# A change to a kernel

A Trainium2 kernel in Tile. Each change is traced through the code before it is run; then its result is given, and at the end why.

## The inputs

From the reference program:

~~~python
D_MODEL = 2048
BATCH = 1
SEQ = 256
DEPTH = 1
SSM_HEAD_DIM = 64
SSM_HEADS = D_MODEL // SSM_HEAD_DIM
D_SSM = SSM_HEADS * SSM_HEAD_DIM
SSM_GROUPS = 8
HEADS_PER_GROUP = SSM_HEADS // SSM_GROUPS
D_STATE = 128
CONV_WIDTH = 4
SSD_CHUNK = 128
D_XBC = D_SSM + 2 * SSM_GROUPS * D_STATE
ATT_HEAD_DIM = 128
ATT_HEADS = D_MODEL // ATT_HEAD_DIM
D_ATT = ATT_HEADS * ATT_HEAD_DIM
DILATION_PAIRS = ((128, 1), (512, 4), (2048, 16))
ATT_BLOCK = 128
D_MIX = D_SSM + D_ATT
IN_SPLITS = (D_SSM,
             D_SSM + D_XBC,
             D_SSM + D_XBC + SSM_HEADS,
             D_SSM + D_XBC + SSM_HEADS + D_ATT,
             D_SSM + D_XBC + SSM_HEADS + 2 * D_ATT)
D_IN_PROJ = D_SSM + D_XBC + SSM_HEADS + 3 * D_ATT
D_FF = 4 * D_MODEL
EPS = 1e-6
kernel_name = "hymba_ssd_dilated_swa_sqrelu"
_drawn_inputs = setup_inputs
def setup_inputs(seed: int = 0) -> dict:
    key = jax.random.key(seed)
    ks = jax.random.split(key, 16)
    L = DEPTH
    def gain(k, n):
        return 1.0 + 0.1 * jax.random.normal(k, (L, n), jnp.float32)
    dt0 = jnp.exp(jax.random.uniform(ks[5], (L, SSM_HEADS), jnp.float32,
                                     math.log(1e-3), math.log(1e-1)))
    dt_bias = dt0 + jnp.log(-jnp.expm1(-dt0))
    return {
        "x": jax.random.normal(ks[0], (BATCH, SEQ, D_MODEL), jnp.float32),
        "norm_mix_pre": gain(ks[1], D_MODEL),
        "w_in": jax.random.normal(ks[2], (L, D_MODEL, D_IN_PROJ), jnp.float32) * D_MODEL ** -0.5,
        "conv_w": jax.random.normal(ks[3], (L, CONV_WIDTH, D_XBC), jnp.float32) * CONV_WIDTH ** -0.5,
        "conv_b": 0.01 * jax.random.normal(ks[4], (L, D_XBC), jnp.float32),
        "dt_bias": dt_bias,
        "a_log": jnp.log(jax.random.uniform(ks[6], (L, SSM_HEADS), jnp.float32, 1.0, 16.0)),
        "d_skip": gain(ks[7], SSM_HEADS),
        "ssm_norm_w": gain(ks[8], D_SSM),
        "w_out": jax.random.normal(ks[9], (L, D_MIX, D_MODEL), jnp.float32) * D_MIX ** -0.5,
        "norm_mix_post": gain(ks[10], D_MODEL),
        "norm_mlp_pre": gain(ks[11], D_MODEL),
        "w_up": jax.random.normal(ks[12], (L, D_MODEL, D_FF), jnp.float32) * D_MODEL ** -0.5,
        "w_down": jax.random.normal(ks[13], (L, D_FF, D_MODEL), jnp.float32) * D_FF ** -0.5,
        "norm_mlp_post": gain(ks[14], D_MODEL),
    }
def setup_inputs(seed=0):
    import zlib
    import numpy as np
    out = dict(_drawn_inputs(seed))
    spreads = {}
    factors = {'conv_b': 5.587}
    for name, (base, spread) in spreads.items():
        noise = np.random.default_rng([zlib.crc32(name.encode()), seed]).standard_normal(out[name].shape)
        drawn = base * np.exp(spread * noise) if base else spread * noise
        out[name] = __import__('jax').numpy.asarray(drawn.astype(out[name].dtype))
    for name, factor in factors.items():
        out[name] = (out[name] * factor).astype(out[name].dtype)
    return out
~~~

## The kernel

This version passes the check below. Parts that the changes do not touch are left out, as marked.

~~~python
from collections import deque
from contextlib import ExitStack
import numpy as np
import concourse.bass as bass
import concourse.tile as tile
from concourse import mybir
from concourse._compat import with_exitstack
F32 = mybir.dt.float32
F32R = mybir.dt.float32r
BF16 = mybir.dt.bfloat16
AF = mybir.ActivationFunctionType
ALU = mybir.AluOpType
P = 128
S = 256
D = 2048
NT = S // P
NK = D // P
DSSM = 2048
NG = 8
HPG = 4
HD = 64
NST = 128
NH = 16
DH = 128
DFF = 8192
EPS = 1e-6
COL_Z = 0
COL_X = DSSM
COL_B = COL_X + DSSM
COL_C = COL_B + NG * NST
COL_DT = COL_C + NG * NST
COL_Q = COL_DT + 32
COL_K = COL_Q + NH * DH
COL_V = COL_K + NH * DH
NB = 512
KB = 2
MASKED = -1.0e30
PAIRS = ((128, 1), (512, 4), (2048, 16))
AHEAD = 1_000_000
BUFS = 5
EARLY = 5
LATE = 3
WARM = 6
STAY = 4
EIGHT = 8
FINE = 4
# ... lines 47 to 53 left out
    def ln_count(q, k):
        d = q[:, None] - k[None, :]
        n = sum(((d >= 0) & (d <= w) & (d % r == 0)).astype(np.int64) for w, r in PAIRS)
        return np.where(n > 0, np.log(np.maximum(n, 1)), MASKED)
# ... lines 58 to 61 left out
def hymba_layer(ctx: ExitStack, tc: tile.TileContext, x, norm_mix_pre, w_in, conv_w, conv_b, dt_bias, a_log,
# ... lines 63 to 65 left out
    w_in, w_out, w_up, w_down = w_in[0], w_out[0], w_up[0], w_down[0]
    xt = x[0].rearrange("(t p) d -> p t d", p=P)
    ot = out[0].rearrange("(t p) d -> p t d", p=P)
    cp = ctx.enter_context(tc.tile_pool(name="cp", bufs=1))
    edge = ctx.enter_context(tc.tile_pool(name="edge", bufs=1, side="right"))
    edge.tile([P, 120], F32, name="edge_r")
    wp = ctx.enter_context(tc.tile_pool(name="wp", bufs=1))
    pacc = ctx.enter_context(tc.tile_pool(name="pacc", bufs=6, space=bass.MemoryType.PSUM))
    psm = ctx.enter_context(tc.tile_pool(name="psm", bufs=2, space=bass.MemoryType.PSUM))
    dram = ctx.enter_context(tc.tile_pool(name="dram", bufs=1, space=bass.MemoryType.DRAM))
    qp = ctx.enter_context(tc.tile_pool(name="qp", bufs=NK // 4))
    ma = ctx.enter_context(tc.tile_pool(name="ma", bufs=4))
    us = []
    def quad(shape, dtype=F32R):
        return qp.tile(shape, dtype, name="q", tag="q")
    def oct_(pool, shape, dtype=F32R):
        return pool.tile(shape, dtype, name="m", tag="m")
    def new_u():
        us[:] = [quad([P, 4, 2, S]) for _ in range(NK // 4)]
    def u(k):
        return us[k // 4][:, k % 4]
    new_u()
    mix = [tuple(oct_(ma, [P, EIGHT, S]) for _ in range(2)) for _ in range(2)]
    def part(k):
        return *mix[k // EIGHT], k % EIGHT
    cst = cp.tile([P, consts.shape[1]], F32, name="cst")
# ... lines 92 to 96 left out
    ones = cp.tile([P, P], F32, name="ones")
    half = cp.tile([P, 16], F32, name="half")
    cp.tile([P, 80], F32, name="edge_l")
    def bank():
        return pacc.tile([P, NB], F32, name="acc")
    def psmall():
        return psm.tile([P, NB], F32, name="ps")
    def rsqrt_mean(dst, sums, n):
        m = cp.tile(list(sums.shape), F32, name="rm", bufs=2)
        nc.vector.tensor_scalar(m, sums, 1.0 / n, EPS, op0=ALU.mult, op1=ALU.add)
        nc.gpsimd.tensor_tensor(dst, m, half[:, :sums.shape[1]], op=ALU.pow)
    def split(hi, lo, src, scale=None):
        if scale is None:
            return (nc.scalar.activation(hi, src, AF.Copy),
                    nc.vector.tensor_tensor(lo, src, hi.bitcast(F32), op=ALU.subtract))
        return (nc.scalar.activation(hi, src, AF.Copy, scale=scale),
                nc.vector.scalar_tensor_tensor(lo, src, scale, hi.bitcast(F32), op0=ALU.mult, op1=ALU.subtract))
    def fetch(src, k0, c0, step=KB, into=None):
        raw = wp.tile([P, KB, NB], F32, name="raw", bufs=4) if into is None else into
        for j in range(0, KB, step):
            rs = slice((k0 + j) * P, (k0 + j + step) * P)
            nc.sync.dma_start(raw[:, j:j + step], src[rs, c0:c0 + NB].rearrange("(k p) n -> p k n", p=P))
        return raw
    def parts():
        return [wp.tile([P, KB, NB], F32R, name=n, bufs=BUFS) for n in ("hi", "lo")]
    behind = []
    def weights(src, k0, c0, fetch=fetch):
        with tc.high_priority(offset=AHEAD):
            raw = fetch(src, k0, c0)
            hi, lo = parts()
            with ExitStack() as order:
                while behind:
                    order.enter_context(tc.issue_after(behind.pop().ins))
                split(hi, lo, raw)
        return hi, lo
    waiting = deque()
    def pump(n=1):
        for _ in range(n):
            if waiting:
                work = waiting.popleft()
                if next(work, work) is not work:
                    waiting.append(work)
    def drain():
        while waiting:
            pump()
    def row_tiles(src, c0, ks, acc, acts, first=True, last=True, lag=0, at_end=None, pumps=1, fetch=fetch):
        held = {}
        n = len(ks)
        for i in range(n + lag):
# ... lines 146 to 160 left out
            pump(pumps)
    def gemm_tokens(src, c0, acts, nk, lag=0, at_end=None, pumps=1):
        acc = [bank() for _ in range(NT)]
        row_tiles(src, c0, range(nk // KB), acc, acts, True, True, lag, at_end, pumps)
        return acc
    def features():
        return [bank().rearrange("p (b s) -> p b s", b=2) for _ in range(4)]
    def products(acc, hi, lo, k0, order):
        for f, j in order:
            nc.tensor.matmul(acc[f], hi[:, j, f * P:(f + 1) * P], u(k0 + j), start=k0 + j == 0, stop=False,
                             skip_group_check=True)
        for f, j in order:
            nc.tensor.matmul(acc[f][:, 0], lo[:, j, f * P:(f + 1) * P], u(k0 + j)[:, 0], start=False,
                             stop=k0 + j == NK - 1, skip_group_check=True)
    def gemm_features(src, c0):
        acc = features()
        for k0 in range(0, NK, KB):
            hi, lo = weights(src, k0, c0)
            edges = k0 in (0, NK - KB)
            for fs in [(f,) for f in range(4)] if edges else [range(4)]:
                products(acc, hi, lo, k0, [(f, j) for f in fs for j in range(KB)])
            pump()
        return acc
    def added(dst, acc):
        with tc.high_priority(offset=AHEAD):
            for f, a in enumerate(acc):
                nc.scalar.activation(dst[:, f], a[:, 1], AF.Copy)
                nc.vector.tensor_tensor(dst[:, f], a[:, 0], dst[:, f], op=ALU.add)
    def act_u(k):
        t = us[k // 4]
        return t[:, :, 0], t[:, :, 1], k % 4
    sq1 = cp.tile([P, NT, 4], F32, name="sq1")
    rstd = cp.tile([P, NT], F32, name="rstd")
    par = cp.tile([P, P], F32, name="par")
    cw = cp.tile([P, 4, 32], F32, name="cw")
    bias_b = cp.tile([P, 32], F32, name="bias_b")
    a_b = cp.tile([P, 32], F32, name="a_b")
    skip_b = cp.tile([P, 32], F32, name="skip_b")
# ... lines 199 to 202 left out
    xp = xp_.enter_context(tc.tile_pool(name="xp", bufs=1, side="right", reuse_waits="tile"))
    xs0 = xp.tile([P, NT, D], F32, name="xs0")
    pre = xp.tile([16, P], F32, name="pre")
    rows = xp.tile([64, P], F32, name="rows")
    crow = xp.tile([P, P], F32, name="crow")
    def warm(n):
        p = psmall()
        for _ in range(n):
            nc.tensor.matmul(p[:, 0:P], ones, ones, start=True, stop=True)
    def load_x(k0):
        cs = slice(k0 * P, (k0 + KB) * P)
        nc.sync.dma_start(xs0[:, :, cs], xt[:, :, cs])
    def load_parameters():
        for r, src in enumerate((norm_mlp_pre, ssm_norm_w)):
            nc.sync.dma_start(rows[16 * r:16 * r + 16], src[0].rearrange("(k p) -> k p", p=P))
        nc.sync.dma_start(rows[32:64], conv_b[0].rearrange("(k p) -> k p", p=P))
        nc.sync.dma_start(crow, conv_w[0].rearrange("w (k p) -> (w k) p", p=P))
        nc.sync.dma_start(cst[:, P:], consts[:, P:])
        for dst, src in ((bias_b, dt_bias), (a_b, a_log), (skip_b, d_skip)):
            nc.sync.dma_start(dst, src[0].partition_broadcast(P))
    def turn_parameters():
        q = psmall()
        nc.tensor.transpose(q[:, 0:64], rows, ident[0:64, 0:64])
        nc.tensor.transpose(q[:, P:2 * P], crow, ident)
        nc.vector.tensor_copy(par[:, 16:80], q[:, 0:64])
        nc.vector.tensor_copy(cw.rearrange("p a b -> p (a b)"), q[:, P:2 * P])
    spare = [bank() for _ in range(2)]
    def turn_x(k0):
        q = [psmall() for _ in range(KB)] if k0 % (2 * KB) else spare
        for f in range(KB):
            for t in range(NT):
                ks = slice((k0 + f) * P, (k0 + f + 1) * P)
                nc.tensor.transpose(q[f][:, t * P:(t + 1) * P], xs0[:, t, ks], ident)
        return q
    def split_x(k0, q, f):
        return split(u(k0 + f)[:, 0], u(k0 + f)[:, 1], q[f][:, :S], w_pre[:, k0 + f:k0 + f + 1])
    def squares(i):
        c, t = divmod(i, NT)
        junk = xp.tile([P, NB], BF16, name="junk", bufs=2)
        nc.scalar.activation(junk, xs0[:, t, c * NB:(c + 1) * NB], AF.Square, accum_out=sq1[:, t, c:c + 1])
    def first_block():
        acc = features()
        raws = {}
        def load(k0):
            raws[k0] = fetch(w_in, k0, COL_B, step=1 if k0 < FINE else KB)
        def part(k0, hi, lo, js):
            split(hi[:, js], lo[:, js], raws[k0][:, js])
# ... lines 250 to 286 left out
    with tc.high_priority(offset=2 * AHEAD), tc.manual_schedule():
# ... lines 288 to 295 left out
    sq = cp.tile([P, NT], F32, name="sq")
    nc.vector.tensor_reduce(sq, sq1, axis=mybir.AxisListType.X, op=ALU.add)
    rsqrt_mean(rstd, sq, D)
    def over_partitions(dst, col):
        p = psmall()
        for t in range(NT):
            dg = cp.tile([P, P], F32, name="dg", bufs=2)
            nc.vector.tensor_scalar(dg, ident, col[:, t:t + 1], None, op0=ALU.mult)
            nc.tensor.matmul(p[:, t * P:(t + 1) * P], ones, dg, start=True, stop=True)
        nc.vector.tensor_copy(dst, p[:, :S])
    rbc = cp.tile([P, S], F32, name="rbc")
    over_partitions(rbc, rstd)
    rbq = cp.tile([P, S], F32, name="rbq")
    nc.vector.tensor_scalar(rbq, rbc, DH ** -0.5, None, op0=ALU.mult)
    mid = ExitStack()
    mp = mid.enter_context(tc.tile_pool(name="mp", bufs=1))
    ssd = ExitStack()
    sp1 = ssd.enter_context(tc.tile_pool(name="sp1", bufs=1, side="right", reuse_waits="tile"))
    dt = cp.tile([P, NT, 32], F32, name="dt")
    dA = cp.tile([P, NT, 32], F32, name="dA")
    acs = cp.tile([P, NT, 32], F32, name="acs")
    eacs = cp.tile([P, 32], F32, name="eacs")
    toend = cp.tile([P, 32], F32, name="toend")
    acs_d = dram.tile([32, S], F32, name="acs_d")
    def steps():
        raw = sp1.tile([P, NK, 32], F32, name="raw_dt")
        nc.scalar.dma_start(raw, w_in[:, COL_DT:COL_DT + 32].rearrange("(k p) n -> p k n", p=P))
        wdt = sp1.tile([P, NK, 64], F32R, name="wdt")
        split(wdt[:, :, 0:32], wdt[:, :, 32:64], raw)
        yield
        yield
        acc = psmall()
        for k in range(NK):
            nc.tensor.matmul(acc[:64, :S], wdt[:, k], u(k)[:, 0], start=k == 0, stop=False)
            nc.tensor.matmul(acc[:64, :S], wdt[:, k], u(k)[:, 1], start=False, stop=k == NK - 1)
        both = sp1.tile([64, S], F32, name="both")
        nc.vector.tensor_copy(both, acc[:64, :S])
        yield
        p = psmall()
        for t in range(NT):
            nc.tensor.matmul(p[:, t * 32:(t + 1) * 32], both[:, t * P:(t + 1) * P], two[:64], start=True, stop=True)
        y = sp1.tile([P, NT, 32], F32, name="dt_y")
        for t in range(NT):
            nc.vector.scalar_tensor_tensor(y[:, t], p[:, t * 32:(t + 1) * 32], rstd[:, t:t + 1], bias_b,
                                           op0=ALU.mult, op1=ALU.add)
        e = sp1.tile([P, NT, 32], F32, name="dt_e")
        nc.vector.scalar_tensor_tensor(e, y, -1.0, y, op0=ALU.mult, op1=ALU.min)
        nc.scalar.activation(e, e, AF.Exp)
        r = sp1.tile([P, NT, 32], F32, name="dt_r")
        nc.vector.tensor_scalar(r, e, 2.0, None, op0=ALU.add)
        nc.vector.reciprocal(r, r)
        s = sp1.tile([P, NT, 32], F32, name="dt_s")
        nc.vector.tensor_mul(s, e, r)
        q = sp1.tile([P, NT, 32], F32, name="dt_q")
        nc.vector.tensor_mul(q, s, s)
        h = sp1.tile([P, NT, 32], F32, name="dt_h")
# ... lines 352 to 356 left out
        ea = sp1.tile([P, 32], F32, name="dt_a")
# ... lines 358 to 364 left out
        for t in range(NT):
            nc.tensor.matmul(p[:, t * 32:(t + 1) * 32], triu, dA[:, t], start=True, stop=True)
        nc.tensor.matmul(p[:, 64:96], ones, dA[:, 0], start=True, stop=True)
        nc.vector.tensor_copy(acs.rearrange("p t h -> p (t h)"), p[:, 0:64])
        nc.scalar.activation(eacs, acs[:, 1], AF.Exp)
# ... lines 370 to 372 left out
        for t in range(NT):
            nc.tensor.matmul(p[:32, t * P:(t + 1) * P], dA[:, t], triu, start=True, stop=True)
        rowed = sp1.tile([32, S], F32, name="rowed")
        nc.vector.tensor_copy(rowed, p[:32, :S])
        nc.scalar.dma_start(acs_d, rowed)
    def conv_block(c0, ft0, acc=None):
        acc = acc or gemm_features(w_in, c0)
        dst = mp.tile([P, 4, S], F32, name="cT", bufs=5)
        for b in range(2):
            added(dst[:, 2 * b:2 * b + 2], acc[2 * b:2 * b + 2])
        for b in range(2):
            pad = sp1.tile([P, 2, S + 3], F32, name="pad", bufs=2)
            nc.gpsimd.memset(pad[:, :, 0:3], 0.0)
            nc.vector.tensor_tensor(pad[:, :, 3:], dst[:, 2 * b:2 * b + 2], rbc[:, None, :].to_broadcast([P, 2, S]),
                                    op=ALU.mult)
            for f in range(2):
                ft = ft0 + 2 * b + f
                d = dst[:, 2 * b + f]
                nc.vector.tensor_scalar(d, pad[:, f, 3:], cw[:, 3, ft:ft + 1], None, op0=ALU.mult)
                for w in (2, 1, 0):
                    nc.vector.scalar_tensor_tensor(d, pad[:, f, w:w + S], cw[:, w, ft:ft + 1], d,
                                                   op0=ALU.mult, op1=ALU.add)
                nc.scalar.activation(d, d, AF.Silu, bias=cb[:, ft:ft + 1])
        return dst
    def gate_block(c0):
        acc = gemm_tokens(w_in, c0, act_u, NK)
        dst = mp.tile([P, NT, NB], F32, name="tk", bufs=3)
        for t in range(NT):
            nc.scalar.activation(dst[:, t], acc[t], AF.Silu, scale=rstd[:, t:t + 1])
        return dst
    def ssd_group(sp, g, bT, cT, xT, z):
        hs = slice(HPG * g, HPG * (g + 1))
        bc = sp.tile([P, HPG, S], F32, name="bc")
        nc.scalar.dma_start(bc, acs_d[hs].partition_broadcast(P))
        p = psmall()
        for c in range(NT):
            cs = slice(c * P, (c + 1) * P)
            nc.tensor.matmul(p[:, cs], bT[:, cs], cT[:, cs], start=True, stop=True)
        nc.tensor.transpose(p[:, S:S + P], bT[:, 0:P], ident)
        cbm = sp.tile([P, NT, P], F32, name="cbm")
        nc.vector.tensor_tensor(cbm, p[:, :S].rearrange("p (c i) -> p c i", c=NT),
                                triu[:, None, :].to_broadcast([P, NT, P]), op=ALU.mult)
        bn = sp.tile([P, P], F32, name="bn")
        nc.vector.tensor_copy(bn, p[:, S:S + P])
# ... lines 417 to 420 left out
        xs = sp.tile([P, NT, HPG, HD], F32, name="xs")
        nc.scalar.activation(xs.rearrange("p c r d -> p c (r d)"), p, AF.Copy)
        xdt = sp.tile([P, NT, HPG, HD], F32, name="xdt")
        for c in range(NT):
            nc.vector.tensor_tensor(xdt[:, c], xs[:, c], dt[:, c, hs, None].to_broadcast([P, HPG, HD]), op=ALU.mult)
        xdd = sp.tile([P, HPG, HD], F32, name="xdd")
        nc.gpsimd.tensor_tensor(xdd, xdt[:, 0], toend[:, hs, None].to_broadcast([P, HPG, HD]), op=ALU.mult)
        for c in range(NT):
            nc.gpsimd.tensor_tensor(xs[:, c], xs[:, c], skip_b[:, hs, None].to_broadcast([P, HPG, HD]), op=ALU.mult)
        yield
        for c in range(NT):
            m = bc[:, :, c * P:(c + 1) * P]
            for r in range(HPG):
                h = HPG * g + r
                nc.vector.tensor_scalar(m[:, r], m[:, r], acs[:, c, h:h + 1], 0.0, op0=ALU.subtract, op1=ALU.min)
            nc.scalar.activation(m, m, AF.Exp)
            nc.vector.tensor_tensor(m, m, cbm[:, c, None, :].to_broadcast([P, HPG, P]), op=ALU.mult)
        p = psmall()
        nc.tensor.matmul(p[:, :S], bn, xdd.rearrange("p r d -> p (r d)"), start=True, stop=True)
        st = sp.tile([P, HPG * HD], F32, name="st")
        nc.vector.tensor_copy(st, p[:, :S])
        yield
        nc.tensor.matmul(p[:, S:], cT[:, P:], st, start=True, stop=True)
        yo = sp.tile([P, HPG, HD], F32, name="yo")
        nc.vector.tensor_tensor(yo, p[:, S:].rearrange("p (r d) -> p r d", r=HPG),
                                eacs[:, hs, None].to_broadcast([P, HPG, HD]), op=ALU.mult)
        nc.gpsimd.tensor_tensor(xs[:, 1], xs[:, 1], yo, op=ALU.add)
        p = psmall().rearrange("p (c r d) -> p c r d", c=NT, r=HPG)
        for c in range(NT):
            for r in range(HPG):
                nc.tensor.matmul(p[:, c, r], bc[:, r, c * P:(c + 1) * P], xdt[:, c, r], start=True, stop=True)
        yg = sp.tile([P, NT, HPG * HD], F32, name="yg")
        nc.vector.tensor_tensor(yg, p.rearrange("p c r d -> p c (r d)"), xs.rearrange("p c r d -> p c (r d)"),
                                op=ALU.add)
        nc.vector.tensor_tensor(yg, yg, z, op=ALU.mult)
        gs = sp.tile([P, NT], F32, name="gs")
        for c in range(NT):
            junk = sp.tile([P, HPG * HD], BF16, name="gj")
            nc.scalar.activation(junk, yg[:, c], AF.Square, accum_out=gs[:, c:c + 1])
        gr = sp.tile([P, NT], F32, name="gr")
# ... lines 461 to 474 left out
    sp = ssd.enter_context(tc.tile_pool(name="sp", bufs=2, side="right", reuse_waits="tile"))
    for hb in range(2):
        bT = conv_block(COL_B + hb * NB, 16 + 4 * hb, first if hb == 0 else None)
        if hb == 0:
            waiting.append(steps())
# ... lines 480 to 487 left out
    def attention(ap, h, qT, kT, v):
        s = psmall()
        nc.tensor.matmul(s[:, 0:P], qT[:, 0:P], kT[:, 0:P], start=True, stop=True)
        nc.tensor.matmul(s[:, P:3 * P], qT[:, P:], kT, start=True, stop=True)
        sm = ap.tile([P, 3 * P], F32, name="sm", bufs=3)
        mx = ap.tile([P, 2], F32, name="mx", bufs=3)
        den = ap.tile([P, 2], F32, name="den", bufs=3)
        spans = ((slice(0, P), m0), (slice(P, 3 * P), m1))
        for t, (cs, mk) in enumerate(spans):
            nc.vector.tensor_tensor_reduce(sm[:, cs], s[:, cs], mk, op0=ALU.add, op1=ALU.min, scale=-1.0,
                                           scalar=3.0e38, accum_out=mx[:, t:t + 1])
            nc.scalar.activation(sm[:, cs], sm[:, cs], AF.Exp, bias=mx[:, t:t + 1], scale=-1.0,
                                 accum_out=den[:, t:t + 1])
        nc.vector.reciprocal(den, den)
        for t, (cs, mk) in enumerate(spans):
            nc.vector.tensor_scalar(sm[:, cs], sm[:, cs], den[:, t:t + 1], None, op0=ALU.mult)
        yield
        p = psmall()
# ... lines 506 to 508 left out
        pT = ap.tile([P, 3 * P], F32, name="pT", bufs=3)
        nc.scalar.activation(pT, p[:, :3 * P], AF.Copy)
        yield
        o = psmall()
        nc.tensor.matmul(o[:, :S], v[:, 0], pT[:, :S], start=True, stop=False)
        nc.tensor.matmul(o[:, P:S], v[:, 1], pT[:, S:], start=False, stop=True)
        h_, l_, i = part(NH + h)
        split(h_[:, i], l_[:, i], o[:, :S])
    def queries(c0, scale):
        acc = gemm_features(w_in, c0)
        dst = mp.tile([P, 4, S], F32, name="cT", bufs=5)
        for b in range(2):
            d = dst[:, 2 * b:2 * b + 2]
            added(d, acc[2 * b:2 * b + 2])
            nc.vector.tensor_tensor(d, d, scale[:, None, :].to_broadcast([P, 2, S]), op=ALU.mult)
        return dst
    for hb in range(4):
        qT = queries(COL_Q + hb * NB, rbq)
        kT = queries(COL_K + hb * NB, rbc)
        if hb == 0:
            drain()
            ssd.close()
            mb = ctx.enter_context(tc.tile_pool(name="mb", bufs=4, side="right", reuse_waits="tile"))
            mix.extend(tuple(oct_(mb, [P, EIGHT, S]) for _ in range(2)) for _ in range(2))
            ap_ = ExitStack()
            ap = ap_.enter_context(tc.tile_pool(name="ap", bufs=2, side="right", reuse_waits="tile"))
        acc = gemm_tokens(w_in, COL_V + hb * NB, act_u, NK)
        v = mp.tile([P, NT, NB], F32, name="tk", bufs=3)
# ... lines 537 to 540 left out
    ssq = cp.tile([P, NT, 4], F32, name="ssq")
    ssh = cp.tile([P, NT, 4], F32, name="ssh")
    rm = cp.tile([P, NT], F32, name="rmix")
    rmlp = cp.tile([P, NT], F32, name="rmlp")
    rff = cp.tile([P, NT], F32, name="rff")
    def columns(n):
        return slice(n * NB, (n + 1) * NB)
    acc = [bank() for _ in range(2 * NT)]
    for k in range(EARLY):
        for b in range(2):
            row_tiles(w_out, b * NB, [k], acc[b::2], part, k == 0, False, pumps=2 if k < 2 else 1)
    assert not waiting
    ap_.close()
    mid.close()
    pp = ctx.enter_context(tc.tile_pool(name="pp", bufs=1, reuse_waits="tile"))
    turns = {"raw": 0, "hl": 0}
    def raw_tile():
        turns["raw"] += 1
        if turns["raw"] % 3:
            return wp.tile([P, KB, NB], F32, name="raw", bufs=4)
        return pp.tile([P, KB, NB], F32, name="raw_p", bufs=2)
    def hl_tiles():
        turns["hl"] += 1
        if turns["hl"] % (BUFS + 1):
            return parts()
        return [pp.tile([P, KB, NB], F32R, name=n) for n in ("hi_p", "lo_p")]
    def strip(dtype=F32):
        return pp.tile([P, NB], dtype, name="uu", tag="uu", bufs=2)
    def quarters(t):
        return t.rearrange("p (i s) -> p i s", s=P)
    class Mix:
        def __init__(self, k):
            self.k = k
        def ready(self):
            pass
        def block(self, j, t):
            h_, l_, r = part(self.k * KB + j)
            return tuple(v[:, r, t * P:(t + 1) * P] for v in (h_, l_))
        def whole(self):
            h_, l_, r = part(self.k * KB)
            return tuple(v[:, r:r + KB].bitcast(F32).rearrange("p j (t s) -> p j t s", t=NT) for v in (h_, l_))
        kept = {}
        room = []
        def two(self):
            return quad([P, 2, 2, 4, P])
        def tile(self):
            if not self.room:
                two = self.two()
                self.room.extend(two[:, i] for i in (1, 0))
            return self.room.pop()
        def source(self):
            a = strip()
            h_, l_ = self.whole()
            nc.vector.tensor_tensor(a.rearrange("p (j t s) -> p j t s", j=KB, t=NT), h_, l_, op=ALU.add)
            return quarters(a)
        def sums(self):
            if self.k not in self.kept:
                a, c = self.source(), quarters(strip())
                nc.vector.tensor_tensor(c[:, 0:2], a[:, 0::3], a[:, 1:2].to_broadcast([P, 2, P]), op=ALU.subtract)
                nc.vector.tensor_tensor(c[:, 2], a[:, 0], c[:, 1], op=ALU.add)
                nc.vector.tensor_tensor(c[:, 3], a[:, 2], c[:, 2], op=ALU.subtract)
                d = self.tile()
                split(d[:, 0], d[:, 1], c)
                self.kept[self.k] = d
            self.d = self.kept[self.k]
        def summed(self, i):
            return self.d[:, 0, i], self.d[:, 1, i]
    class Pre(Mix):
        kept = {}
        room = []
        def block(self, j, t):
            v = u(self.k * KB + j)
            return tuple(v[:, i, t * P:(t + 1) * P] for i in range(2))
        def whole(self):
            r = self.k * KB % 4
            v = us[self.k * KB // 4][:, r:r + KB].bitcast(F32)
            return tuple(v[:, :, i].rearrange("p j (t s) -> p j t s", t=NT) for i in range(2))
        def two(self):
            return oct_(ma, [P, 2, 2, 4, P])
    hid = []
    class Hidden(Mix):
        def raw(self):
            r = self.k * KB % EIGHT
            return hid[self.k * KB // EIGHT][:, r:r + KB]
        split_ = {}
        def ready(self):
            if self.k % 2 == 0 or self.k - 1 not in self.split_:
                v = quad([P, 2, 4, S])
                r = self.k // 2 * 4 % EIGHT
                split(v[:, 0], v[:, 1], hid[self.k // 2 * 4 // EIGHT][:, r:r + 4])
                self.split_[self.k // 2 * 2] = v
            self.v = self.split_[self.k // 2 * 2]
            if self.k % 2:
                del self.split_[self.k - 1]
        def block(self, j, t):
            return tuple(self.v[:, i, self.k % 2 * KB + j, t * P:(t + 1) * P] for i in range(2))
        def source(self):
            return self.raw().rearrange("p j (t s) -> p (j t) s", t=NT)
        room = []
        def sums(self):
            self.kept = {}
            super().sums()
    def aside():
        return [pp.tile([P, 3, NB], F32R, name=n) for n in ("xh", "xl")]
    class Group:
        def __init__(self, src, n, acts, by_seven):
            self.src, self.n, self.acts, self.by_seven = src, n, acts, by_seven
        def fetch(self):
            self.raw = [raw_tile() for _ in range(KB)]
            self.hl = [None, None]
            cs = slice(self.n * NB, (self.n + 2) * NB)
            for j in (1, 0) if self.by_seven else (0, 1):
                k = self.acts.k * KB + j
                nc.sync.dma_start(self.raw[j].rearrange("p b n -> p (b n)"), self.src[k * P:(k + 1) * P, cs])
        def add(self):
            if not self.by_seven:
                return
            self.x = pp.tile([P, 3, NB], F32, name="xr")
            (a0, b0), (a1, b1) = ((r[:, 0], r[:, 1]) for r in self.raw)
            e0, s, t4 = (self.x[:, i] for i in range(3))
            for dst, p, q in ((e0, a0, b0), (s, b0, b1), (b0, e0, b1), (t4, b0, a1)):
                nc.vector.tensor_tensor(dst, p, q, op=ALU.add)
        def part(self, j, tiles):
            self.hl[j] = tiles
            split(*tiles, self.raw[j])
        def divide(self):
            self.acts.ready()
            for j in (1, 0) if self.by_seven else (0, 1):
                if self.hl[j] is None:
                    self.part(j, hl_tiles())
            if self.by_seven:
                self.xhl = aside()
                split(*self.xhl, self.x)
        def plain(self, acc, first=False, last=False, ts=(0, 1), bs=(0, 1)):
            for j in range(KB):
                hi, lo = self.hl[j]
                for t in ts:
                    a_h, a_l = self.acts.block(j, t)
                    for b in bs:
                        a = acc[b + 2 * t]
                        nc.tensor.matmul(a, a_h, hi[:, b], start=first and j == 0, stop=False)
                        nc.tensor.matmul(a, a_h, lo[:, b], start=False, stop=False)
                        nc.tensor.matmul(a, a_l, hi[:, b], start=False, stop=last and j == KB - 1)
        def seven(self, acc, more, first, last):
            block, summed = self.acts.block, self.acts.summed
            (a0, e1), (a1, b1) = ([[v[:, b] for v in hl] for b in range(2)] for hl in self.hl)
            e0, s, t4 = ([v[:, i] for v in self.xhl] for i in range(3))
            for dst, (a_h, a_l), (hi, lo), own in (
                    (acc[0], block(1, 0), a1, False), (acc[1], summed(3), b1, False),
                    (more[0], block(0, 0), a0, True), (more[2], summed(2), e1, True),
                    (more[1], summed(1), e0, True), (more[3], summed(0), s, True), (acc[2], block(1, 1), t4, False)):
                nc.tensor.matmul(dst, a_h, hi, start=own and first, stop=False)
                nc.tensor.matmul(dst, a_h, lo, start=False, stop=False)
                nc.tensor.matmul(dst, a_l, hi, start=False, stop=own and last)
    groups = []
    def plan(src, n, kind, order):
        first = len(groups)
        groups.extend(Group(src, n, kind(abs(k)), by_seven) for k, by_seven in order)
        return range(first, len(groups))
    def order_of(ks, by_seven):
        return [(k, k in by_seven) for k in ks]
    at = {"fetch": 0, "add": 0, "sums": 0, "divide": 0}
    def advance(to, sums=True):
        with tc.high_priority(offset=AHEAD):
            for what, last in (("fetch", to + 2), ("divide", to), ("add", to + 1), ("sums", to + 1)):
                while at[what] <= min(last, len(groups) - 1):
                    g = groups[at[what]]
                    if what == "divide" and at["add"] == at["divide"]:
                        g.add()
                        at["add"] += 1
                    if what == "sums":
                        if g.by_seven:
                            g.acts.sums()
                    else:
                        getattr(g, what)()
                    at[what] += 1
    def run(unit, acc, more, combine=None, hooks={}, to=None, started=False):
        sevens = [i for i in unit if groups[i].by_seven]
        for i in unit[:to]:
            advance(i + 2)
            if i in sevens:
                groups[i].seven(acc, more, i == sevens[0], i == sevens[-1])
            else:
                groups[i].plain(acc, first=i == unit[0] and not started, last=i == unit[-1])
            if sevens and i == sevens[-1]:
                combine(more)
            if i - unit[0] in hooks:
                hooks[i - unit[0]]()
    def combined(r):
        def combine(more):
            u_ = strip()
            nc.scalar.activation(r[0, 0], more[0], AF.Copy)
            nc.vector.tensor_tensor(u_, r[0, 0], more[2], op=ALU.subtract)
            nc.vector.tensor_tensor(r[1, 0], more[3], u_, op=ALU.add)
            nc.vector.tensor_tensor(r[0, 1], more[1], u_, op=ALU.add)
            nc.vector.tensor_tensor(r[1, 1], more[3], r[0, 1], op=ALU.add)
        return combine
    def final(r, acc, t, b):
        nc.vector.tensor_tensor(r[t, b], acc[b + 2 * t], r[t, b], op=ALU.subtract if b else ALU.add)
    def four():
        return {(t, b): pp.tile([P, NB], F32, name="r", bufs=4) for t in range(NT) for b in range(2)}
    def squared(r, acc, t, b, n):
        nc.scalar.activation(acc[b + 2 * t], r, AF.Square, accum_out=ssq[:, t, n:n + 1])
    def weighted(r, n):
        nc.vector.tensor_mul(r, r, wpost[:, n])
    def some_of(t):
        v = cp.tile([P, 1], F32, name="some", bufs=4)
        nc.vector.tensor_scalar(v, ssq[:, t, 0:1], ssq[:, t, 1:2], D * EPS, op0=ALU.add, op1=ALU.add)
        return v
    def scale_of(dst, t, some):
        v = cp.tile([P, 1], F32, name="mean", bufs=2)
        nc.vector.tensor_scalar(v, ssq[:, t, 2:3], some, None, op0=ALU.add)
        m = cp.tile([P, 1], F32, name="mean", bufs=2)
        nc.vector.tensor_scalar(m, ssq[:, t, 3:4], v, 1.0 / D, op0=ALU.add, op1=ALU.mult)
        nc.gpsimd.tensor_tensor(dst[:, t:t + 1], m, half[:, 0:1], op=ALU.pow)
    def load_wpost(pool, src):
        w = oct_(pool, [P, 4, NB], F32)
        nc.gpsimd.dma_start(w.rearrange("p n c -> p (n c)"), src[0].partition_broadcast(P))
        return w
    wo0 = plan(w_out, 0, Mix, order_of(range(EARLY, 16), (6, 9, 12)))
    wo1 = plan(w_out, 2, Mix, order_of((0, 1, 6, 2, 4, 3, 9, 5, 12, 7, 8, 10, 11, 13, 14, 15), (6, 4, 9, 12, 8)))
    up = [plan(w_up, 2 * n, Pre,
               order_of(range(8), ()) if n == 0 else
               order_of((0, 1, 3, 2, 5, 4, 7, 6), (3, 5, 7)) if n < 7 else
               order_of((0, 1, 3, 2, 5, 4, 6, 7), (3, 5))) for n in range(8)]
    down = [plan(w_down, 2 * n, Hidden, order_of(range(32), range(4, 27, 3) if n == 0 else range(3, 25, 3)))
            for n in range(2)]
    region = tc.manual_schedule()
    region.__enter__()
    more = [psmall(), bank(), psmall(), bank()]
    r0 = four()
    def first_end():
        for t in range(NT):
            for b in range(2):
                final(r0, acc, t, b)
                squared(r0[t, b], acc, t, b, b)
        for t in range(NT):
            some[t] = some_of(t)
    some = {}
    run(wo0, acc, more, combined(r0), {len(wo0) - 1: first_end}, started=True)
    acc, more = more, acc
    r1 = {}
    h = []
    def early_loads():
        nonlocal wpost
        wpost = load_wpost(ma, norm_mix_post)
        t4 = oct_(ma, [P, 4, NB], F32)
        r1.update({(t, b): t4[:, 2 * t + b] for t in range(NT) for b in range(2)})
    def load_h(pool, src):
        for t in range(NT):
            h.append(oct_(pool, [P, D], F32))
            nc.gpsimd.dma_start(h[t], src[:, t])
    def first_weighted():
        for t in range(NT):
            for b in range(2):
                weighted(r0[t, b], b)
    wpost = None
    run(wo1, acc, more, combined(r1),
        {5: early_loads, 8: lambda: load_h(ma, xt), 9: first_weighted}, to=-LATE)
    late = wo1[-LATE:]
    hd = dram.tile([P, NT, D], F32, name="hd")
    new_u()
    def sum_up(t, n):
        r = (r0, r1)[n // 2][t, n % 2]
        nc.vector.scalar_tensor_tensor(h[t][:, columns(n)], r, rm[:, t:t + 1], h[t][:, columns(n)],
                                       op0=ALU.mult, op1=ALU.add)
    def turn(t, n):
        for f in range(4):
            k = 4 * n + f
            nc.tensor.transpose(more[n][:, f * P:(f + 1) * P], h[t][:, k * P:(k + 1) * P], ident)
    def split_turned(t, n):
        v = quarters(strip())
        for f in range(4):
            k = 4 * n + f
            nc.scalar.activation(v[:, f], more[n][:, f * P:(f + 1) * P], AF.Copy, scale=w_mlp[:, k:k + 1])
        hi, lo = (us[n][:, :, i, t * P:(t + 1) * P] for i in range(2))
        nc.vector.tensor_copy(hi, v)
        nc.vector.tensor_tensor(lo, v, hi.bitcast(F32), op=ALU.subtract)
    def square_sums(t):
        for n in range(4):
            nc.scalar.activation(strip(BF16), h[t][:, columns(n)], AF.Square, accum_out=ssh[:, t, n:n + 1])
        v = cp.tile([P, 1], F32, name="some", bufs=4)
        nc.vector.tensor_reduce(v, ssh[:, t], axis=mybir.AxisListType.X, op=ALU.add)
        m = cp.tile([P, 1], F32, name="mean", bufs=2)
        nc.vector.tensor_scalar(m, v, D * EPS, 1.0 / D, op0=ALU.add, op1=ALU.mult)
        nc.gpsimd.tensor_tensor(rmlp[:, t:t + 1], m, half[:, 0:1], op=ALU.pow)
        nc.gpsimd.dma_start(hd[:, t], h[t])
    def last_of(t, b):
        final(r1, acc, t, b)
        squared(r1[t, b], acc, t, b, 2 + b)
        if b == 0:
            weighted(r1[t, b], 2)
            return
        scale_of(rm, t, some[t])
        nc.gpsimd.tensor_mul(r1[t, b], r1[t, b], wpost[:, 3])
    lead = up[0][:LATE]
    x_, y_, z_ = (groups[i] for i in late)
    g0, g1, g2 = (groups[i] for i in lead)
    advance(late[-1])
    with tc.high_priority(offset=AHEAD):
        g0.part(0, [v[:, 0:KB] for v in aside()])
    for b in range(2):
        for g in (x_, y_, z_):
            g.plain(acc, last=g is z_, ts=(0,), bs=(b,))
        last_of(0, b)
    sum_up(0, 0)
    sum_up(0, 1)
    x_.plain(acc, ts=(1,))
    advance(lead[0])
    y_.plain(acc, ts=(1,))
# ... lines 851 to 853 left out
    with tc.high_priority(offset=AHEAD):
        g1.part(0, hl_tiles())
    split_turned(0, 0)
    z_.plain(acc, last=True, ts=(1,))
    advance(lead[1])
    split_turned(0, 1)
    g0.plain(acc, first=True, ts=(0,))
    for b in range(2):
        last_of(1, b)
    turn(0, 2)
    g1.plain(acc, ts=(0,))
# ... lines 865 to 868 left out
    with tc.high_priority(offset=AHEAD):
# ... lines 870 to 873 left out
    split_turned(0, 2)
    g0.plain(acc, first=True, ts=(1,))
    split_turned(1, 1)
    advance(lead[2])
    sum_up(1, 2)
    g1.plain(acc, ts=(1,))
# ... lines 880 to 882 left out
    g2.plain(acc, ts=(0,))
    turn(1, 3)
    split_turned(1, 2)
    g2.plain(acc, ts=(1,))
# ... lines 887 to 890 left out
    def up_end(r, acc, n):
        def end():
            for t in range(NT):
                for b in range(2):
                    if n:
                        final(r, acc, t, b)
                    nc.scalar.activation(r[t, b], r[t, b] if n else acc[b + 2 * t], AF.Relu, scale=rmlp[:, t:t + 1])
                    nc.scalar.activation(r[t, b], r[t, b], AF.Square)
            ending.append((r, acc, n))
        return end
    def turned():
        r, acc, n = ending.popleft()
        hid.append(oct_(mb if n < 4 else ma, [P, EIGHT, S], F32))
        for t in range(NT):
            for b in range(2):
                bk = acc[b + 2 * t]
                for f in range(4):
                    nc.tensor.transpose(bk[:, f * P:(f + 1) * P], r[t, b][:, f * P:(f + 1) * P], ident)
                nc.scalar.activation(hid[n][:, 4 * b:4 * b + 4, t * P:(t + 1) * P],
                                     bk.rearrange("p (f s) -> p f s", f=4), AF.Copy)
    for n in range(8):
        r = four()
        unit = up[n] if n else up[0][LATE:]
        hooks = {len(unit) - 1: up_end(r, acc, n)}
        if n:
            hooks[1] = turned
        else:
            hooks.update({i: Pre(k).sums for i, k in ((0, 3), (1, 5), (2, 7))})
        run(unit, acc, more, combined(r), hooks, started=n == 0)
        acc, more = more, acc
    r0 = four()
    run(down[0], acc, more, combined(r0), {1: turned, 31: first_end})
    acc, more = more, acc
    h.clear()
    r1.clear()
    def late_loads():
        nonlocal wpost
        wpost = load_wpost(mb, norm_mlp_post)
        t4 = oct_(mb, [P, 4, NB], F32)
        r1.update({(t, b): t4[:, 2 * t + b] for t in range(NT) for b in range(2)})
    run(down[1], acc, more, combined(r1),
        {8: late_loads, 18: lambda: load_h(mb, hd), 20: first_weighted}, to=-LATE)
    late = down[1][-LATE:]
    advance(late[-1])
    def finish(t):
        def end(b):
            final(r1, acc, t, b)
            squared(r1[t, b], acc, t, b, 2 + b)
            weighted(r1[t, b], 2 + b)
        return end
    def results(t):
        scale_of(rff, t, some[t])
        for n, cs in enumerate((slice(0, 256), slice(256, 512), *(slice(c, c + NB) for c in (512, 1024, 1536)))):
            q = max(n - 1, 0)
            r = (r0, r1)[q // 2][t, q % 2]
            nc.vector.scalar_tensor_tensor(h[t][:, cs], r[:, cs.start - q * NB:cs.stop - q * NB], rff[:, t:t + 1],
                                           h[t][:, cs], op0=ALU.mult, op1=ALU.add)
            (nc.sync, nc.scalar)[n % 2].dma_start(ot[:, t, cs], h[t][:, cs])
    for t in range(NT):
        for b in range(2):
            for i in late:
                groups[i].plain(acc, last=i == late[-1], ts=(t,), bs=(b,))
            finish(t)(b)
        results(t)
    region.__exit__(None, None, None)
_INS = ['x', 'norm_mix_pre', 'w_in', 'conv_w', 'conv_b', 'dt_bias', 'a_log', 'd_skip', 'ssm_norm_w', 'w_out',
        'norm_mix_post', 'norm_mlp_pre', 'w_up', 'w_down', 'norm_mlp_post']
def kernel(**inputs):
    import concourse.bacc as _bacc
    from concourse.bass_utils import run_bass_kernel_spmd as _run
    nc = _bacc.Bacc("TRN2", target_bir_lowering=False, num_devices=1)
    given = {name: np.ascontiguousarray(inputs[name]) for name in _INS}
    given["consts"] = constants()
    arrays, args = {}, []
    for name, a in given.items():
        arrays[f"in_{name}_dram"] = a
        args.append(nc.dram_tensor(f"in_{name}_dram", a.shape, mybir.dt.from_np(a.dtype), kind="ExternalInput").ap())
    args.append(nc.dram_tensor("out_0_dram", (1, S, D), F32, kind="ExternalOutput").ap())
# ... lines 969 to 973 left out
~~~

## The check

Each version is built for the chip and then run in the instruction-level simulator with its race detector on. The run must end, and the outputs must be finite and agree with the reference within bounds. A version can fail by a data race, a semaphore race, a deadlock, NaN or inf, wrong values, a read of memory that it has not written, or a refusal by the build. The simulator fills memory that was never written with NaN and refuses most reads of bytes that still belong to an earlier tile. Tile gives a tile its slot at its first write; tiles of one tag take their slots in the order in which the code first writes them, while other ready work may be reordered; a deadlock over slots is found when the kernel is built.

## Change 1, to the kernel above

~~~diff
--- before.py
+++ after.py
@@ -596,7 +596,7 @@
         def sums(self):
             if self.k not in self.kept:
                 a, c = self.source(), quarters(strip())
-                nc.vector.tensor_tensor(c[:, 0:2], a[:, 0::3], a[:, 1:2].to_broadcast([P, 2, P]), op=ALU.subtract)
+                nc.vector.tensor_tensor(c[:, 0:2], a[:, 1::2], a[:, 0:2], op=ALU.subtract)
                 nc.vector.tensor_tensor(c[:, 2], a[:, 0], c[:, 1], op=ALU.add)
                 nc.vector.tensor_tensor(c[:, 3], a[:, 2], c[:, 2], op=ALU.subtract)
                 d = self.tile()
@@ -652,14 +652,16 @@
             for j in (1, 0) if self.by_seven else (0, 1):
                 k = self.acts.k * KB + j
                 nc.sync.dma_start(self.raw[j].rearrange("p b n -> p (b n)"), self.src[k * P:(k + 1) * P, cs])
+            if self.by_seven:
+                nc.gpsimd.dma_start(self.raw[0][:, 1], self.src[k * P + P:(k + 2) * P, (self.n + 1) * NB:cs.stop],
+                                    accum_op=ALU.add)
         def add(self):
             if not self.by_seven:
                 return
             self.x = pp.tile([P, 3, NB], F32, name="xr")
-            (a0, b0), (a1, b1) = ((r[:, 0], r[:, 1]) for r in self.raw)
-            e0, s, t4 = (self.x[:, i] for i in range(3))
-            for dst, p, q in ((e0, a0, b0), (s, b0, b1), (b0, e0, b1), (t4, b0, a1)):
-                nc.vector.tensor_tensor(dst, p, q, op=ALU.add)
+            nc.vector.tensor_tensor(self.x[:, 0], self.raw[0][:, 1], self.raw[0][:, 0], op=ALU.subtract)
+            nc.vector.tensor_tensor(self.x[:, 1:3], self.raw[1], self.x[:, 0:1].to_broadcast([P, KB, NB]),
+                                    op=ALU.subtract)
         def part(self, j, tiles):
             self.hl[j] = tiles
             split(*tiles, self.raw[j])
@@ -668,6 +670,8 @@
             for j in (1, 0) if self.by_seven else (0, 1):
                 if self.hl[j] is None:
                     self.part(j, hl_tiles())
+                if j and self.by_seven:
+                    self.add()
             if self.by_seven:
                 self.xhl = aside()
                 split(*self.xhl, self.x)
@@ -683,12 +687,12 @@
                         nc.tensor.matmul(a, a_l, hi[:, b], start=False, stop=last and j == KB - 1)
         def seven(self, acc, more, first, last):
             block, summed = self.acts.block, self.acts.summed
-            (a0, e1), (a1, b1) = ([[v[:, b] for v in hl] for b in range(2)] for hl in self.hl)
-            e0, s, t4 = ([v[:, i] for v in self.xhl] for i in range(3))
+            (a0, s), (a1, b1) = ([[v[:, b] for v in hl] for b in range(2)] for hl in self.hl)
+            x0, x1, x2 = ([v[:, i] for v in self.xhl] for i in range(3))
             for dst, (a_h, a_l), (hi, lo), own in (
                     (acc[0], block(1, 0), a1, False), (acc[1], summed(3), b1, False),
-                    (more[0], block(0, 0), a0, True), (more[2], summed(2), e1, True),
-                    (more[1], summed(1), e0, True), (more[3], summed(0), s, True), (acc[2], block(1, 1), t4, False)):
+                    (more[0], block(0, 0), a0, True), (more[3], summed(0), s, True),
+                    (more[2], summed(2), x0, True), (more[1], summed(1), x2, True), (acc[2], block(1, 1), x1, False)):
                 nc.tensor.matmul(dst, a_h, hi, start=own and first, stop=False)
                 nc.tensor.matmul(dst, a_h, lo, start=False, stop=False)
                 nc.tensor.matmul(dst, a_l, hi, start=False, stop=own and last)
@@ -699,15 +703,12 @@
         return range(first, len(groups))
     def order_of(ks, by_seven):
         return [(k, k in by_seven) for k in ks]
-    at = {"fetch": 0, "add": 0, "sums": 0, "divide": 0}
+    at = {"fetch": 0, "sums": 0, "divide": 0}
     def advance(to, sums=True):
         with tc.high_priority(offset=AHEAD):
-            for what, last in (("fetch", to + 2), ("divide", to), ("add", to + 1), ("sums", to + 1)):
+            for what, last in (("fetch", to + 2), ("divide", to), ("sums", to + 1)):
                 while at[what] <= min(last, len(groups) - 1):
                     g = groups[at[what]]
-                    if what == "divide" and at["add"] == at["divide"]:
-                        g.add()
-                        at["add"] += 1
                     if what == "sums":
                         if g.by_seven:
                             g.acts.sums()
@@ -730,13 +731,13 @@
         def combine(more):
             u_ = strip()
             nc.scalar.activation(r[0, 0], more[0], AF.Copy)
-            nc.vector.tensor_tensor(u_, r[0, 0], more[2], op=ALU.subtract)
+            nc.vector.tensor_tensor(u_, more[2], r[0, 0], op=ALU.add)
             nc.vector.tensor_tensor(r[1, 0], more[3], u_, op=ALU.add)
             nc.vector.tensor_tensor(r[0, 1], more[1], u_, op=ALU.add)
             nc.vector.tensor_tensor(r[1, 1], more[3], r[0, 1], op=ALU.add)
         return combine
     def final(r, acc, t, b):
-        nc.vector.tensor_tensor(r[t, b], acc[b + 2 * t], r[t, b], op=ALU.subtract if b else ALU.add)
+        nc.vector.tensor_tensor(r[t, b], acc[b + 2 * t], r[t, b], op=ALU.add)
     def four():
         return {(t, b): pp.tile([P, NB], F32, name="r", bufs=4) for t in range(NT) for b in range(2)}
     def squared(r, acc, t, b, n):
@@ -757,13 +758,13 @@
         w = oct_(pool, [P, 4, NB], F32)
         nc.gpsimd.dma_start(w.rearrange("p n c -> p (n c)"), src[0].partition_broadcast(P))
         return w
-    wo0 = plan(w_out, 0, Mix, order_of(range(EARLY, 16), (6, 9, 12)))
+    wo0 = plan(w_out, 0, Mix, order_of((5, 6, 7, 9, 10, 8, 11, 12, 13, 14, 15), (6, 9, 8, 12)))
     wo1 = plan(w_out, 2, Mix, order_of((0, 1, 6, 2, 4, 3, 9, 5, 12, 7, 8, 10, 11, 13, 14, 15), (6, 4, 9, 12, 8)))
     up = [plan(w_up, 2 * n, Pre,
                order_of(range(8), ()) if n == 0 else
-               order_of((0, 1, 3, 2, 5, 4, 7, 6), (3, 5, 7)) if n < 7 else
-               order_of((0, 1, 3, 2, 5, 4, 6, 7), (3, 5))) for n in range(8)]
-    down = [plan(w_down, 2 * n, Hidden, order_of(range(32), range(4, 27, 3) if n == 0 else range(3, 25, 3)))
+               order_of((0, 2, 3, 1, 4, 5, 7, 6), (3, 1, 5, 7)) if n < 7 else
+               order_of((0, 2, 3, 4, 1, 5, 6, 7), (3, 1))) for n in range(8)]
+    down = [plan(w_down, 2 * n, Hidden, order_of(range(32), range(4, 29, 3) if n == 0 else range(3, 28, 3)))
             for n in range(2)]
     region = tc.manual_schedule()
     region.__enter__()
@@ -915,7 +916,7 @@
         if n:
             hooks[1] = turned
         else:
-            hooks.update({i: Pre(k).sums for i, k in ((0, 3), (1, 5), (2, 7))})
+            hooks.update({i: Pre(k).sums for i, k in ((0, 3), (1, 1), (2, 5), (3, 7))})
         run(unit, acc, more, combined(r), hooks, started=n == 0)
         acc, more = more, acc
     r0 = four()
~~~

### Trace

1. Hunks in order.
- `sums`: `c[:, 0:2]` becomes `a[:, 1::2] - a[:, 0:2]`; strips of tag `uu`.
- `Group.fetch`: an accumulating DMA on the gpsimd queue into `raw[0][:, 1]`.
- `add`: two vector ops instead of four, into `xr`.
- `divide`: `add` is called after the `j == 1` part.
- `seven`: new operand names and order over `more[0..3]`, `acc[0..2]`.
- `at`/`advance`: the `add` stage goes.
- `combined`, `final`: signs.
- Orders: wo0 has sevens 6, 9, 8, 12; up[1..6] has 3, 1, 5, 7; up[7] has 3, 1; down has nine each.
- Hooks of up[0]: `Pre(k).sums` for 3, 1, 5, 7.

2. Algebra. Let A0..A3 be the quarters (j t). Then c0 = A1-A0, c1 = A3-A1, c2 = A0+c1, c3 = A2-c2. In `fetch` a seven loops j = 1, 0, so the k left over is `acts.k * KB`; rows `k * P + P:(k + 2) * P` are those of j = 1 and the columns are the second block. So `raw[0][:, 1]` = b0+b1 = s. Then x0 = s-a0, x1 = a1-x0, x2 = b1-x0 = a0-b0.
- C(0,0): m0 + A2·a1 = A0·a0 + A2·a1.
- r01 = m1+m2+m0 = c1·b1 + A0·s; with c3·b1 this is A0·b0 + A2·b1.
- r10 = m3+m2+m0 = A3·s - c1·a0; with A3·x1 it is A1·a0 + A3·a1.
- r11 = m3 + r01 = A1·s + c1·b1 = A1·b0 + A3·b1.
All four are right with `final` always adding. Values close.

3. Legality of the accumulating DMA. The Trainium skill's DMA page gives accumulation to the gpsimd queue only, and it is issued there. It also warns that an accumulate must wait for the earlier DMA on the same bytes; both write one Tile tile, so Tile orders them. Shapes are [128, 512] on both sides. `u_ = more[2] + r[0, 0]` has one PSUM input. Closed.

4. Who writes `xr` before `split(*self.xhl, self.x)`? `if j and self.by_seven: self.add()` runs at j = 1, the first trip. It reads `raw[0]` before `part(0)`, which only reads it. Closed.

5. Start and stop flags. Every unit still starts and ends with a plain group (wo0 5..15, up 0..6 or 0..7, down 0..31), and the first seven starts all four `more` banks. Late groups 13..15 of wo1 and 29..31 of down[1] stay plain.

6. Slots of `ma`. Pre's pair tiles: A holds 3 and 1, B holds 5 and 7; still two tiles. In up[7] only A is used, so `hid[6]`, written at its hook 1, can take B's slot; `hid[7]` comes in down[0]. Closed.

7. Slots of `qp` (4), with nine Hidden sevens. The odd count makes k = 28 of down[0] share a pair tile with k = 3 of down[1]. Sums for group i+3 run at step i. At step 25: split tiles (24,25), (26,27), the pair tile of 22/25, and the new one: four. At down[1] step 3: split tiles (2,3), (4,5), the shared tile, the new tile for 6/9: four. Steps 9, 15, 21 give the same count. Mix needs three pair tiles, as before. The limit holds.

8. Slots of `xh`/`xl`. `aside()` makes them in `pp` with one buffer each. `run` calls `advance(i + 2)` before the matmuls of i, so the division of position p is written at step p-2. Before the change, sevens in up[1..6] sat at positions 2, 4, 6: the division of 4 stands at step 2, just before `seven` at 2, and ACT merely waits for PE, which needs nothing newer from ACT. In the new order `(0, 2, 3, 1, 4, 5, 7, 6)` sevens sit at 2, 3, 5, 6. Does position 3 still work? Its division stands at step 1.

9. Step 1 of unit n (n = 1..6), by engine:
- `advance`: `split(*self.xhl, self.x)` for position 3: ACT writes `xh`, DVE writes `xl`. The single slot is held by position 2's tile, divided at step 0, until `seven` at position 2 has read it.
- PE: plain matmuls of position 1.
- `hooks[1] = turned`: PE transposes into `bk = acc[b + 2 * t]`, then ACT copies `bk` to `hid[n - 1]`.
- Step 2, PE: `seven` at position 2 starts `more[0]`, ...

Which banks are these? `acc, more = more, acc` after each unit makes the `acc` that `turned` pops the present `more`. So `seven` at 2 must wait for the ACT copies in `turned`.

10. The cycle: ACT's `xh` write for position 3 waits for PE's `seven` at 2; `seven` at 2 waits for ACT's copies out of `bk`; those copies are written after the `xh` write on ACT, whose queue the Trainium skill calls strict FIFO. Within that queue order nothing can move.

Can the copies get ahead of the `xh` write? That needs the scheduler to reorder ACT. The code is inside `region = tc.manual_schedule()`, and the surrounding lines place each `part` and `advance` by hand between `plain` calls, e.g. lending `aside()` to `g0.part`, which points to written order per engine. The split also carries `high_priority`, which if anything puts it earlier; but a scheduler that skips blocked work could let the copies through. The printed lines do not settle that.

11. Other neighbours. Positions 5 and 6: the division of 6 is at step 4, waiting for `seven` at 5, with no hook between, so PE gets through. up[7] has sevens at 2 and 4, down[0] starts at 4, wo0 at 1, 3, 5, 7: spacing of at least two, without the cycle. Unit up[1] therefore meets it first.

12. Weighing. The arithmetic, flags, pair tiles and the accumulating DMA hold. The one fault found is the slot cycle over `xh` in up[1], between adjacent sevens at positions 2 and 3 and the `turned` hook. If the manual region keeps written order per engine, it should be met as a deadlock, probably when the kernel is built; if ACT may be reordered there, the version should pass.

Verdict before the run: it deadlocks (chance of passing: 32 in 100).

### Result

The version deadlocked.

~~~text
DeadlockException: Deadlock detected!
Tile xh_7687 (needed by I-7689, InstActivation from kernel.py::110) is waiting for a slot of tag 'xh' (without tag= or offset=, a tile's tag is its name) of pool 'pp' (bufs=1); all of that tag's slots are held by xh_7643.
Tile raw_7770 (needed by I-7772, InstDMACopy from kernel.py::654) is waiting for a slot of tag 'raw' (without tag= or offset=, a tile's tag is its name) of pool 'wp' (bufs=4); all of that tag's slots are held by raw_7628, raw_7629, raw_7672, raw_7736.
If the tiles on a line above must be live at the same time, raise bufs= for their tag or give some of them another tag.
  line 970, in kernel: with tile.TileContext(nc) as tc:
~~~

## Trying a fix

Steps 9 and 10 found it. Counting back from `raw_7770` in the printed loops, `xh_7643` belongs to position 2 and `xh_7687` to position 3, whose ACT write I-7689 precedes `turned`'s copies. The `raw_7770` line is the stalled fetch of position 7, a consequence. Those copies must precede that write.

~~~diff
--- before.py
+++ after.py
@@ -915,5 +915,5 @@
         hooks = {len(unit) - 1: up_end(r, acc, n)}
         if n:
-            hooks[1] = turned
+            hooks[0] = turned
         else:
             hooks.update({i: Pre(k).sums for i, k in ((0, 3), (1, 1), (2, 5), (3, 7))})
~~~

With the hook at step 0, ACT empties the banks before step 1 writes position 3's `xh`, so `seven` at 2 can start. The transposes need only the previous unit's `r`, already written on ACT by `up_end`. `hid[6]` still comes after `up[6]`'s last use of its slot, and `down[0]` keeps its hook at 1. The remaining risk is a later fault that this one hid, in the quad slots of `down` or a bound. Chance of passing: 85 in 100.

The patched version passed the check.

The run confirms that moving `turned` to step 0 opens the circle, with every by-seven group of the change kept; the patched version was not run on a chip. It cures the fault; only position 0's matmuls now stand between `up_end` and the transposes on PE, where those of position 1 stood there too. "those copies must precede that write" is too strong: by-seven positions kept apart would do too. "need only": the transposes also queue behind position 0's matmuls. `up[7]` needed no move, and no other printed place needs mending.

## Why change 1 failed

The deciding rule is that a tile of a one-buffer tag cannot be written until the previous one's last reader is done. Together with written order per engine inside `tc.manual_schedule()`, an earlier blocked write then holds back everything later on its engine. `aside()` gives `xh` its single slot.

Before the change the by-seven groups of `up[1]` to `up[6]` stood at positions 2, 4 and 6. Position 4 was divided at step 2, after the copies of `turned`. The build found the circle, so no program exists.

The trace in hindsight. The forecast was right. Steps 9 and 10 decided it, and they hold on recount.

Step 10 left one guess open, whether ACT could run the copies ahead of the blocked write inside the manual region. The result settles it: they did not get ahead. The message does not name the unit, but its tile names narrow it. `raw_7628` and `raw_7629`, the two tiles of position 4, are both of tag `raw`, while `raw_tile` gives every third tile to `raw_p`. By the printed calls of `raw_tile`, that fits only `up[1]` and `up[4]` of `up[1]` to `up[6]`. `up[1]` comes first and has the same circle, which agrees with step 11. The patched version keeps the pairs at positions 2 and 3 and at 5 and 6, and it passed. That bears out step 11 on the second pair, and no second fault showed in the arithmetic, the pair tiles or the accumulating DMA.

To carry over. When an order list changes in a manually scheduled pipeline that prepares work ahead into a one-buffer tag, check each pair of consecutive users: at the step where the second is prepared, ask whether releasing the first needs, directly or through another engine, any later instruction of the engine that prepares the second, including those in hooks.
